# A change to a kernel

A Trainium2 kernel in raw Bass. Each change is traced through the code before it is run; then its result is given, and at the end why.

## The inputs

From the reference program:

~~~python
D_MODEL = 2048
BATCH = 1
SEQ = 256
DEPTH = 1
N_MEM = 256
D_MIX = 2 * D_MODEL
D_SSD = D_MIX // 2
D_SC = D_MIX - D_SSD
SSD_HEADDIM = 64
SSD_HEADS = D_SSD // SSD_HEADDIM
SSD_GROUPS = 4
SSD_STATE = 128
SSD_CONV = 4
SSD_CHUNK = 256
D_XBC = D_SSD + 2 * SSD_GROUPS * SSD_STATE
DT_MIN = 1e-3
DT_MAX = 1e-1
SC_CONV = 3
SC_GROUPS = 16
XA_HEADS = 4
XA_HEADDIM = 128
D_XA = XA_HEADS * XA_HEADDIM
D_FF = ((8 * D_MODEL + 3 * 256 - 1) // (3 * 256)) * 256
NORM_EPS = 1e-5
D_IN_PROJ = D_SSD + D_XBC + SSD_HEADS + 3 * D_SC
IN_SPLITS = [D_SSD,
             D_SSD + D_XBC,
             D_SSD + D_XBC + SSD_HEADS,
             D_SSD + D_XBC + SSD_HEADS + D_SC,
             D_SSD + D_XBC + SSD_HEADS + 2 * D_SC]
D_MIX_2 = D_MODEL
D_POOL = D_MIX_2 // 4
D_HYENA = 3 * D_MIX_2 // 8
D_GMLP = D_MIX_2 - D_POOL - D_HYENA
POOL_WINDOWS = (2, 4, 8, 16)
N_POOL_GROUPS = len(POOL_WINDOWS)
POOL_GROUP_DIM = D_POOL // N_POOL_GROUPS
HYENA_GROUP_DIM = 128
CHUNK = 128
def setup_inputs(seed=0):
    out = dict(first_inputs(seed))
    for name, value in second_inputs(seed + 1).items():
        if name != "x":
            out[name + "_2"] = value
    return out
def setup_inputs(seed=0):
    import zlib
    import numpy as np
    out = dict(_drawn_inputs(seed))
    spreads = {}
    factors = {'ssd_conv_b': 3.171,
     'd_skip': 6.956,
     'ssd_norm': 4.543,
     'sc_norm': 4.616,
     'mem_norm': 8.0,
     'norm_xa': 8.0,
     'norm_ffn': 4.46,
     'pool_b_2': 6.734,
     'hy_short_b_2': 8.0,
     'hy_filt_freq1_2': 8.0,
     'hy_filt_freq2_2': 23.059,
     'gm_ln_g_2': 3.082,
     'gm_ln_b_2': 8.0,
     'ffn_conv_b_2': 5.179,
     'norm_ffn_2': 3.046}
    for name, (base, spread) in spreads.items():
        noise = np.random.default_rng([zlib.crc32(name.encode()), seed]).standard_normal(out[name].shape)
        drawn = base * np.exp(spread * noise) if base else spread * noise
        out[name] = __import__('jax').numpy.asarray(drawn.astype(out[name].dtype))
    for name, factor in factors.items():
        out[name] = (out[name] * factor).astype(out[name].dtype)
    return out
~~~

## The kernel

This version passes the check below. Parts that the changes do not touch are left out, as marked.

~~~python
from collections import deque
import concourse.bass as bass
from concourse import mybir
F32 = mybir.dt.float32
F32R = mybir.dt.float32r
ALU = mybir.AluOpType
ACT = mybir.ActivationFunctionType
AX = mybir.AxisListType
L = 256
D = 2048
KT = 16
FT = 44
# ... lines 13 to 16 left out
NW = 4
# ... lines 18 to 43 left out
A_ATT = dict(kT=0, v=1024)
# ... lines 45 to 51 left out
class Queue:
    def __init__(self, name, sem):
        self.name, self.sem, self.n, self.items = name, sem, 0, []
    def add(self, fn, waits, inc):
        tok = None
# ... lines 57 to 59 left out
        self.items.append((flat(waits), fn, inc))
# ... lines 61 to 82 left out
        self.ap, self.free = ap, []
# ... lines 84 to 86 left out
    def take(self):
        assert self.slots, "no buffer left"
        return self.slots.popleft()
    def give(self, slot, *toks):
        slot.free = flat(toks)
        self.slots.append(slot)
def program(nc, T_):
    sems = []
    def sem(name):
        g = nc.semaphore(name)
        s = g.__enter__()
        sems.append(g)
# ... lines 99 to 126 left out
    def act(fn, *w):
        return q["act"].add(fn, w, True)
    def dve(fn, *w):
        return q["dve"].add(fn, w, True)
    def pool(fn, *w):
        return q["pool"].add(fn, w, True)
# ... lines 133 to 139 left out
    def done():
        return [(x.sem, x.n) for x in q.values() if x.n and x.name != "sp"]
    def P(name, i=0, n=1, p=128):
        return par[0:p, POFF[name] + i:POFF[name] + i + n]
    def a_(off, n, p=128):
        return A[0:p, off:off + n]
    TR = Ring([Tt[:, i * 256:(i + 1) * 256] for i in range(NT)])
# ... lines 147 to 155 left out
    def load_mem(i):
        dma("sp", s_mem[i], memT[:, i * 1024:(i + 1) * 1024], T_["memT"][:, i * 1024:(i + 1) * 1024])
# ... lines 158 to 160 left out
        s.free = [t_pad]
    dve(lambda e: e.tensor_tensor(gg[:, :], P("norm_final", 0, 16), P("norm_mix_2", 0, 16), ALU.mult), t_par)
    def load_x(i):
        dma("sp", s_x[i], hT[:, i * 1024:(i + 1) * 1024], T_["xT"][:, i * 1024:(i + 1) * 1024])
    h = [[None] for _ in range(KT)]
    def hk(k):
        return hT[:, k * 256:(k + 1) * 256]
    def rsqrt(v, y, u, t, vfree=None):
        t1 = act(lambda e: e.activation(u, v, ACT.Sqrt), t, vfree)
        yield
        t2 = dve(lambda e: e.reciprocal(y, u), t1, vfree)
        t3 = dve(lambda e: e.tensor_tensor(u, y, y, ALU.mult), t2)
        t4 = dve(lambda e: e.scalar_tensor_tensor(u, u, -0.5, v, ALU.mult, ALU.mult), t3)
        return dve(lambda e: e.scalar_tensor_tensor(y, u, 1.5, y, ALU.add, ALU.mult), t4)
    def split(items):
        out = []
        for X, k, src, tok, free, *g in items:
            hi = X[:, k * 512:k * 512 + 256]
            sc = g[0] if g else 1.0
            out.append([act(lambda e, hi=hi, src=src, sc=sc: e.activation(hi, src, ACT.Copy, scale=sc), tok, free,
                            t_par if g else None)])
        yield
        for n, (X, k, src, tok, free, *g) in enumerate(items):
# ... lines 184 to 188 left out
            out[n].append(dve(fn, out[n][0], tok, free))
        return out
    root_tok = [None]
    class Norm:
        def __init__(self, n):
            self.n, self.i, self.bank, self.acc, self.atok = n, 0, AUX.take(), None, None
        def pair(self, srcs, scales=(1.0, 1.0)):
            ss = []
            for (src, tok), sc in zip(srcs, scales):
                s = TR.take()
                ss.append((s, act(lambda e, s=s, src=src, sc=sc: e.activation(s.ap, src, ACT.Square, scale=sc), tok, s.free)))
# ... lines 200 to 202 left out
            (s0, t0), (s1, t1) = ss
            if i == self.n - 2:
                root_tok[0] = act(lambda e: e.activation(root[:, :], ones[:, 0:1], ACT.Sqrt), t_ones, root_tok[0])
            if i < self.n - 1:
                t = pool(lambda e: e.tensor_tensor(s0.ap, s0.ap, s1.ap, ALU.add), t0, t1)
# ... lines 208 to 215 left out
            t = dve(lambda e: e.tensor_tensor(s0.ap, s0.ap, s1.ap, ALU.add), t0, t1)
            TR.give(s1, t)
            ps, acc = self.bank.ap[:, 0:256], self.acc
            yield
            t1 = pe(lambda e: e.matmul(ps, ones[:, :], acc.ap, start=True, stop=False), self.atok, t_ones, self.bank.free)
            yield
            self.tok = pe(lambda e: e.matmul(ps, ones[:, :], s0.ap, start=False, stop=True), t)
            TR.give(acc, t1)
            TR.give(s0, self.tok)
        def finish(self, n, eps, keep, kfree=None):
            assert self.i == self.n
            v, u = TR.take(), TR.take()
            ps = self.bank.ap[:, 0:256]
            t = dve(lambda e: e.tensor_scalar(v.ap, ps, 1.0 / n, eps, ALU.mult, ALU.add), self.tok, v.free)
            AUX.give(self.bank, t)
            t = yield from rsqrt(v.ap, keep, u.ap, t, [u.free, kfree])
            TR.give(v, t)
# ... lines 233 to 255 stand in the diff
        for i, g in enumerate(groups):
            units.append(dict(src=W[col, g], g=g, kn=kn, w=w, X=X, post=post if i == n - 1 else None,
                              start=i == 0, stop=i == n - 1, mode=mode, col=col, pre=pre if i == 0 else None))
    s_raw = [sem(f"d_raw{i}") for i in range(NRAW)]
    raw_free = [[] for _ in range(NRAW)]
    w_free = [[] for _ in range(NW)]
# ... lines 262 to 266 left out
    def split_unit(i):
        s, r = i % NW, i % NRAW
        src, hi, lo = raw[:, r * UN:(r + 1) * UN], wh[:, s * UN:(s + 1) * UN], wl[:, s * UN:(s + 1) * UN]
        t1 = act(lambda e: e.activation(hi, src, ACT.Copy), raw_tok[i], w_free[s])
        t2 = dve(lambda e: e.tensor_tensor(lo, src, hi.bitcast(F32), ALU.subtract), t1, w_free[s])
        raw_free[r] = [t1, t2]
        split_tok[i] = [t1, t2]
# ... lines 274 to 276 left out
        before = None
# ... lines 278 to 289 left out
    def advance():
        for c in list(chains):
            if c[2] or c not in chains:
                continue
            c[2] = True
            try:
                next(c[1])
                c[2] = False
            except StopIteration:
                chains.remove(c)
    def finish_chains(name=None):
        while any(name is None or c[0] == name for c in chains):
# ... lines 302 to 307 left out
    def chain(name, gen):
        c = [name, gen, True]
        chains.append(c)
        try:
            next(gen)
            c[2] = False
        except StopIteration:
            chains.remove(c)
    def drain(name=None):
        while any(name is None or c[0] == name for c in tasks):
# ... lines 318 to 322 left out
    def run():
        pair = [0]
        dma("sp", s_par, par[:, :], T_["par"])
# ... lines 326 to 328 left out
        dma("sp", s_id, ident[:, :], T_["ident"])
        start()
        n_split = 0
        for i, u in enumerate(units):
            while n_split < min(2 * i + 1, i + 1 + SPLIT_AHEAD, len(units)):
# ... lines 334 to 341 left out
            if u["pre"]:
                u["pre"]()
            s, w, kn = i % NW, u["w"], u["kn"]
            p = pair[0] % 2
            nb = 2 if w == 256 else 1
            while u["start"] and not all(bank_free[p]):
                advance()
            for kk in range(kn):
                k = u["g"] * kn + kk
                x, xt = u["X"](k)
                for c in range(nb):
                    bank = banks[2 * p + c]
                    st, sp = u["start"] and kk == 0, u["stop"] and kk == kn - 1
                    last = c == nb - 1 and kk == kn - 1
                    wt = [split_tok[i] if kk == 0 and c == 0 else None, xt, bank_free[p][c] if st else None]
                    b0 = s * UN + kk * w
                    if u["mode"] == "A":
                        W1, W2 = wh[:, b0 + 128 * c:b0 + 128 * c + 128], wl[:, b0 + 128 * c:b0 + 128 * c + 128]
                        pe(lambda e, bank=bank, W1=W1, x=x, st=st: e.matmul(bank[:, :], W1, x, start=st, stop=False),
                           *wt, inc=False)
                        t = pe(lambda e, bank=bank, W2=W2, x=x, sp=sp: e.matmul(bank[:, 0:256], W2, x[:, 0:256],
                                                                               start=False, stop=sp), inc=last)
                    else:
                        W1, W2 = wh[:, b0:b0 + 256], wl[:, b0:b0 + 256]
                        xh, xl = x[:, c * 128:c * 128 + 128], x[:, 256 + c * 128:384 + c * 128]
                        for m, (l, r) in enumerate([(xh, W1), (xh, W2), (xl, W1)]):
                            t = pe(lambda e, bank=bank, l=l, r=r, st=st, sp=sp, m=m: e.matmul(
                                bank[:, 0:256], l, r, start=st and m == 0, stop=sp and m == 2),
                                *wt, inc=last and m == 2)
            w_free[s] = [t]
            if u["post"]:
                fr = [[] for _ in range(nb)]
                chain(u["post"].__name__, u["post"]([u["col"] * nb + c for c in range(nb)],
# ... lines 375 to 378 left out
            advance()
            step()
    def X1k(k):
        while x1tok[k] is None:
            advance()
        return X1[:, k * 512:(k + 1) * 512], x1tok[k]
    def XGk(k):
        while xgtok[k % 16] is None:
            advance()
            step()
        return XG[:, (k % 16) * 512:(k % 16 + 1) * 512], xgtok[k % 16]
    x1tok, xgtok = [None] * 16, [None] * 16
    x1free = [[]]
    kT = lambda i: a_(A_ATT["kT"] + 256 * i, 256)
    vv = lambda mt: a_(A_ATT["v"] + 512 * mt, 512)
    kT_tok, v_tok = [None] * 4, []
    scale_buf = [RS[:, 0:256], RS[:, 256:512]]
    scale_n = [0]
    def new_scale():
        scale_n[0] += 1
# ... lines 399 to 412 stand in the diff
            toks[k + i] = out[i]
    def input_norm(src, tok, gain, X, toks, key):
        n = Norm(8)
        for k in range(0, 16 + LAG, 2):
# ... lines 417 to 422 left out
        res[key] = (ap, t, i)
    res = {}
    def use_scale(key):
        rs_now["key"] = key
    memc = a_(A_MEM + 4096, 2)
    def fast(gen, n):
        i = 0
        for _ in gen:
            i += 1
            if i % n == 0:
                yield
    def mem_task():
# ... lines 435 to 440 stand in the diff
                   tok, bk.free, t_id)
        yield
        t = act(lambda e: e.activation(memc, bk.ap[:, 0:256:128], ACT.Copy), t)
        AUX.give(bk, t)
        tm["memc"] = t
        scale_last[i] = scale_last[i] + [t]
    def start_x():
# ... lines 448 to 457 stand in the diff
    def post_v(cts, bks, tok, frs):
        col = cts[0] // 2
        while "memc" not in tm:
            yield
        for mt in range(2):
            t = act(lambda e, mt=mt: e.activation(vv(mt)[:, col * 256:(col + 1) * 256], bks[mt][:, 0:256], ACT.Copy,
                                                  scale=memc[:, mt:mt + 1]), tok, tm["memc"])
            v_tok.append(t)
            frs[mt].append(t)
        yield
    tm = {}
    for c in range(2):
        proj(T_["w_k"], c, range(4), XGk, post_k)
    for c in range(2):
        proj(T_["w_v"], c, range(4), XGk, post_v, mode="B")
# ... lines 473 to 476 left out
    def conv(items, ntap, off, wname, nch, bname=None):
        ts = []
        for src, out, wi, stok, ofree in items:
            b = P(bname, wi) if bname else 0.0
            ts.append(act(lambda e, src=src, out=out, wi=wi, b=b: e.activation(
                out, src[:, off:off + 256], ACT.Identity, scale=P(wname, wi), bias=b), stok, ofree, t_par))
        yield
        for k in range(1, ntap):
            for n, (src, out, wi, stok, ofree) in enumerate(items):
                ts[n] = dve(lambda e, k=k, src=src, out=out, wi=wi: e.scalar_tensor_tensor(
                    out, src[:, off + k:off + k + 256], P(wname, k * nch + wi), out, ALU.mult, ALU.add), ts[n], stok)
        return ts
    am = A_MIX
    Uo, Co, Vo = ([a_(am[n] + 256 * i, 256) for i in range(2)] for n in "UCV")
# ... lines 491 to 503 stand in the diff
                         ts[i], u_tok[i], rr[i].free)
            TR.give(ss[i], ts[i])
        ufree[0] = list(ts)
        yield
        j = cts[0] - 32
        ts = yield from conv([(rr[i].ap, Co[i], j + i, ts[i], cfree[0]) for i in range(2)], 3, 1, "sc_w", 16)
        c_tok[:] = ts
# ... lines 511 to 521 stand in the diff
            TR.give(ss[i], ts[i])
        cfree[0] = list(ts)
        yield
        V, sq, v, u, y = (a_(am[n], 512) for n in ("V", "sq", "n0", "n1", "n2"))
        t = act(lambda e: e.activation(sq, V, ACT.Square), ts, scfree[0])
# ... lines 527 to 534 left out
        tt = [dve(lambda e, i=i: e.scalar_tensor_tensor(Vo[i], Vo[i], P("sc_norm", j + i), y[:, 256 * i:256 * i + 256],
                                                        ALU.mult, ALU.mult), t) for i in range(2)]
        scfree[0] = tt
        out = yield from split([(XG, j + i, Vo[i], tt[i], xgfree[0]) for i in range(2)])
        vfree[0] = out
        for i in range(2):
            xgtok[j + i] = out[i]
    scfree = [None]
    xgfree = [[]]
    def begin_sc():
        begin_mix()
        xgfree[0] = done()
# ... lines 547 to 570 stand in the diff
        t4 = act(lambda e: e.activation(b1, x, ACT.Abs), t3)
        t5 = act(lambda e: e.activation(b1, b1, ACT.Exp, scale=-1.0), t4)
        t14 = act(lambda e: e.activation(al[:, 0:1], P("a_log", p=32), ACT.Exp), t_par)
        yield
# ... lines 575 to 591 left out
        for n, (src, tk) in enumerate([(acs, t17), (b4, t13)]):
# ... lines 593 to 596 left out
        yield
        t = act(lambda e: e.activation(dcol, bk.ap[:, 0:128], ACT.Copy), t)
        AUX.give(bk, t)
        tm["dt"] = t
# ... lines 601 to 610 stand in the diff
            yield
            for i in range(2):
                RR.give(rr[i], ts[i])
                out, ofree = dstf(i0 + i)
                t2 = act(lambda e, i=i, out=out: e.activation(out, ss[i].ap, ACT.Silu), ts[i], ofree)
                TR.give(ss[i], t2)
                tm[("xbc", i0 + i)] = t2
                if i0 + i >= 20:
                    tasks.append(["cb", cb_task(i0 + i - 20), 0])
        return post
    def bc_dst(i):
        o = am["BT"] + 256 * (i - 16)
        return a_(o, 256), None
    def cb_task(g):
# ... lines 625 to 628 left out
        B, C = a_(am["BT"] + 256 * g, 256), a_(am["CT"] + 256 * g, 256)
# ... lines 630 to 633 left out
        t = dve(lambda e: e.tensor_tensor(a_(am["cbm"] + 384 * g, 384), bk.ap[:, 0:384], mask, ALU.mult), t, tm["mask"])
        AUX.give(bk, t)
        tm[("cb", g)] = t
    xsfree, zsfree = [[] for _ in range(8)], [[] for _ in range(8)]
    def XS(j):
        return a_(am["XS"] + 256 * (j % 8), 256)
# ... lines 640 to 648 stand in the diff
            tasks.append([f"ssd{j // 4}", ssd_task(j), 0])
    dfree, mfree, xfree = [None, None], [None, None], [None, None]
    gacc = {}
    def ssd_task(j):
# ... lines 653 to 655 left out
        for st in range(2):
            t1 = pe(lambda e, st=st: e.transpose(tb.ap[:, 128 * st:128 * st + 128], xs[:, 128 * st:128 * st + 128], ident[:, :]),
                    xt, tb.free, t_id)
        for hh in range(2):
            t2 = pe(lambda e, hh=hh: e.matmul(bb.ap[:, 256 * hh:256 * hh + 256],
# ... lines 661 to 663 left out
        xdt = a_(am["xdt"][q_], 256)
        for st in range(2):
# ... lines 666 to 669 left out
            t3 = dve(lambda e, o=o, i0=i0, i1=i1: e.tensor_tensor(o, i0, i1, ALU.mult), t1, tm["dt"], xfree[q_])
        Dd, M = a_(am["D"][q_], 768), a_(am["M"][q_], 768)
        for hh in range(2):
            for st in range(2):
# ... lines 674 to 676 left out
                t4 = act(lambda e, o=o, i0=i0, sc=sc: e.activation(o, i0, ACT.Relu, scale=-1.0, bias=sc),
                         t2, tm["dt"], dfree[q_])
        AUX.give(bb, t4)
        t5 = act(lambda e: e.activation(Dd, Dd, ACT.Exp, scale=-1.0), t4)
        yield
        cb = a_(am["cbm"] + 384 * g, 384)
# ... lines 683 to 699 left out
        t8 = dve(lambda e: e.scalar_tensor_tensor(xs, xs, P("d_skip", j), yo, ALU.mult, ALU.add), t7, t1, t_par)
        AUX.give(tb, t8)
        yield
        t9 = pool(lambda e: e.tensor_tensor(xs, xs, ZS(j), ALU.mult), t8, tm[("z", j)])
        zsfree[j % 8] = [t9]
# ... lines 705 to 708 left out
        while j % 4 and gacc.get("n") != j:
# ... lines 710 to 717 left out
        if j % 4 == 3:
            chain(f"norm{g}", ssd_norm_task(g, gacc["s"], gacc["t"]))
    def ssd_norm_task(g, acc, t):
# ... lines 721 to 724 left out
        v, rs = TR.take(), TR.take()
        t = dve(lambda e: e.tensor_scalar(v.ap, bk.ap[:, 0:256], 1.0 / 512, 1e-5, ALU.mult, ALU.add), t, v.free)
        AUX.give(bk, t)
        rt = yield from rsqrt(v.ap, rs.ap, acc.ap, t, rs.free)
# ... lines 729 to 735 stand in the diff
                  for i in (n0, n0 + 1)]
            out = yield from split([(XG, n0 + i, XS(n0 + i), ts[i], xgfree[0]) for i in range(2)])
            for i in range(2):
                xgtok[n0 + i] = out[i]
                xsfree[(n0 + i) % 8] = out[i]
        TR.give(rs, ts)
    def xs_dst(i):
        drain(f"ssd{i // 4 - 2}")
        finish_chains(f"norm{i // 4 - 2}")
        return XS(i), xsfree[i % 8]
# ... lines 746 to 757 stand in the diff
                if k == 0:
                    cur[0] = Norm(8)
                    x1free[0] = done()
                src, tk = [hk(k), hk(k + 1)], h[k:k + 2]
                if k == 0:
                    x1tok[:] = [None] * 16 if gains else x1tok
                    if key == "fin":
                        cur2[0] = Norm(8)
                if gains:
                    yield from gained(k, src, tk, gains, X1, x1tok, x1free[0])
                yield from cur[0].pair(list(zip(src, tk)))
                if key == "fin":
                    yield from cur2[0].pair(list(zip(src, tk)), [P("norm_final", k), P("norm_final", k + 1)])
                if key == "out":
                    for i in range(2):
                        h[k + i] = act(lambda e, i=i: e.activation(hk(k + i), hk(k + i), ACT.Copy, scale=P("norm_final_2", k + i)),
                                       h[k + i])
                if k == 14:
                    while cur[0].i < 8 or (key == "fin" and cur2[0].i < 8):
                        yield
                    ap, si, fr = new_scale()
                    rt = yield from cur[0].finish(D, eps, ap, fr)
                    if key == "fin":
                        yield from second_norm("norm_final", ap, rt)
                    else:
                        res[key] = (ap, rt, si)
        return post
    def second_norm(gain, r1, rt):
        bank, n2 = cur2[0].bank, cur2[0]
        v, u, y = TR.take(), TR.take(), TR.take()
        t = dve(lambda e: e.scalar_tensor_tensor(v.ap, bank.ap[:, 0:256], 1.0 / D, r1, ALU.mult, ALU.mult), n2.tok, rt, v.free)
        AUX.give(bank, t)
# ... lines 790 to 796 left out
        res["fin"] = (ap, t, si)
        yield
        yield
        for k in range(16):
            h[k] = dve(lambda e, k=k: e.scalar_tensor_tensor(hk(k), hk(k), P(gain, k), r1, ALU.mult, ALU.mult), rt, h[k], x1tok[k])
            if k % 2 == 1:
                yield
        scale_last[1 - si] = h[15]
# ... lines 805 to 844 stand in the diff
    def att_task(hd, t):
        yield
        qT = a_(ax["qT"] + 256 * hd, 256)
        sb = AUX.take()
        for st in range(2):
            t = pe(lambda e, st=st: e.matmul(sb.ap[:, 256 * st:256 * st + 256], qT[:, 128 * st:128 * st + 128], kT(hd),
                                             start=True, stop=True), t, kT_tok[hd], sb.free)
        yield
        Pp, PT = a_(ax["P"] + 512 * hd, 512), a_(ax["PT"] + 512 * hd, 512)
        st_ = a_(ax["st"] + 16 * hd, 16)
        tt = []
        for st in range(2):
            mx, nb, sm, ri = (st_[:, 8 * st + i:8 * st + i + 1] for i in range(4))
            src = sb.ap[:, 256 * st:256 * st + 256]
            o = Pp[:, 256 * st:256 * st + 256]
            ta = dve(lambda e, mx=mx, src=src: e.tensor_reduce(mx, src, AX.X, ALU.max), t, pfree[0])
            tb = dve(lambda e, nb=nb, mx=mx: e.tensor_scalar(nb, mx, -SC, None, ALU.mult), ta)
            tt.append((tb, nb, sm, ri, src, o))
        tq = []
        for tb, nb, sm, ri, src, o in tt:
            tc = act(lambda e, nb=nb, sm=sm, src=src, o=o: e.activation(o, src, ACT.Exp, bias=nb, scale=SC, accum_out=sm),
                     tb, ta)
            td = dve(lambda e, sm=sm, ri=ri: e.reciprocal(ri, sm), tc)
            tq.append(dve(lambda e, o=o, ri=ri: e.tensor_scalar(o, o, ri, None, ALU.mult), td))
# ... lines 869 to 877 left out
        t = act(lambda e: e.activation(PT, pb.ap[:, :], ACT.Copy), t)
# ... lines 879 to 886 left out
        t = act(lambda e: e.activation(s.ap, ob.ap[:, 0:256], ACT.Copy), t, s.free)
        AUX.give(ob, t)
        [xgtok[hd]] = yield from split([(XG, hd, s.ap, t, xgfree[0])])
        TR.give(s, xgtok[hd])
    def pre_q():
        begin("xa")
        pfree[0] = done()
        xgfree[0] = pfree[0]
        xgtok[:] = [None] * 16
    for c in range(2):
        proj(T_["w_q"], c, range(4), X1k, post_q, pre=pre_q if c == 0 else None)
    for c in range(8):
        proj(T_["w_o"], c, [0], XGk, residual((lambda k: P("norm_ffn", k), "ffn", 1e-5)))
# ... lines 900 to 910 left out
    def filter_task(fr):
        F, G, dec, w3, hf = (a_(af[n], w) for n, w in (("F", 1024), ("G", 1024), ("dec", 1536), ("w3", 1536), ("hf", 3072)))
        feat, w1, w2 = a_(af["feat"], 256, 33), a_(af["w1"], 64, 33), a_(af["w2"], 64, 64)
        z, kk, z2 = (a_(af["s"] + 256 * i, 256, 64) for i in range(3))
        K = a_(af["K"], 3840).rearrange("p (m c) -> p m c", m=5)
        dma("sp", s_f1, feat, T_["feat"], fr)
        dma("sp", s_f1, w1, T_["f_w1"], fr)
        dma("sp", s_f1, w2, T_["f_w2"], fr)
        t_f1 = dma("sp", s_f1, w3[0:64, :], T_["f_w3"], fr)
        dma("sp", s_fil, F, T_["dftF"], fr)
        dma("sp", s_fil, G, T_["dftG"], fr)
        t_fil = dma("sp", s_fil, dec, T_["decay"], fr)
        for _ in range(8):
            yield
        bk = AUX.take()
        t = pe(lambda e: e.matmul(bk.ap[0:64, 0:256], w1, feat, start=True, stop=True), t_f1, bk.free)
        yield
        t = dve(lambda e: e.tensor_scalar(z, bk.ap[0:64, 0:256], P("f_b1", p=64), P("f_fr1", p=64), ALU.add, ALU.mult), t, t_par)
# ... lines 929 to 939 stand in the diff
        for st in range(2):
            for c in range(4):
                bk = AUX.take()
                t = pe(lambda e, st=st, c=c, bk=bk: e.matmul(bk.ap[:, 0:384], z2[:, 128 * st:128 * st + 128],
# ... lines 944 to 950 left out
                thf.append(t)
                yield
        tk = {}
        for m in range(4):
            for c in range(2):
# ... lines 956 to 965 left out
                tk[m, c] = act(lambda e, m=m, c=c, bk=bk: e.activation(K[:, m, 384 * c:384 * c + 384], bk.ap[:, 0:384], ACT.Copy), t)
# ... lines 967 to 975 left out
    slot_free = [[] for _ in range(16)]
    SG = [None, None]
    def pre_ffn():
        begin("ffn")
        fr = done()
        for i in range(16):
# ... lines 982 to 990 stand in the diff
            SG[i] = ss[i]
    def product(cts, ss, ts, gate):
        gg = list(SG)
        for i in range(2):
# ... lines 995 to 997 left out
        k = cts[0]
        out = yield from split([(XG, (k + i) % 16, ss[i].ap, ts[i], slot_free[(k + i) % 16]) for i in range(2)])
        for i in range(2):
            xgtok[(k + i) % 16] = out[i]
# ... lines 1002 to 1010 stand in the diff
        def p(cts, bks, tok, frs):
            if cts[1] == 15:
                for k in kts:
                    slot_free[k % 16] = [tok]
# ... lines 1015 to 1017 left out
    def ready(kts):
        def f():
            while not all(k in made for k in kts):
                advance()
        return f
    def ffn(Wg, Wu, Wd, pg, pu, pre, norm):
        chunks = [list(range(8 * c, 8 * c + 8)) for c in range(4)] + [list(range(32, 36)), list(range(36, 44))]
        nextc = 0
        for p in range(FT // 2):
            proj(Wg, p, range(4), X1k, pg, pre=pre if p == 0 else None)
            proj(Wu, p, range(4), X1k, pu)
            done_t = 2 * p
            while nextc < 4 and chunks[nextc][-1] < done_t:
                kts = chunks[nextc]
                for c in range(8):
                    proj(Wd, c, [k // 4 for k in kts[::4]], XGk, after_down(kts, residual()),
                         pre=ready(kts) if c == 0 else None)
                nextc += 1
        kts = chunks[4]
        for c in range(8):
            proj(Wd, c, [8], XGk, after_down(kts, residual()), pre=ready(kts) if c == 0 else None)
        kts = chunks[5]
        for c in range(8):
            proj(Wd, c, [k // 4 for k in kts[::4]], XGk, after_down(kts, residual(norm)), pre=ready(kts) if c == 0 else None)
    ffn(T_["w_gate"], T_["w_up"], T_["w_down"], post_gate, post_up, pre_ffn,
# ... lines 1043 to 1046 left out
    def pre_b2():
        drain_tasks()
        begin("fin")
        fr = done()
        for dst, name in ((a_(ab["IF"], 1024), "dftI"), (a_(ab["ws"], 768), "gm_ws"), (a_(ab["bs"], 768), "gm_bs"),
                          (a_(ab["wp"], 512), "pool_w"), (g_(gb["gain"], 1536), "gm_gb")):
            tm["b2"] = dma("sp", s_b2, dst, T_[name], fr)
        tm["b2free"] = fr
        xgtok[:] = [None] * 16
# ... lines 1056 to 1064 stand in the diff
            RR.give(r, t)
        return ts
    zT = lambda e: a_(ab["z"] + 256 * e, 256)
    ztoks = [None] * 6
# ... lines 1069 to 1073 left out
    def post_hx1(cts, bks, tok, frs):
        e0 = cts[0] - 10
        ss = [TR.take() for _ in "ab"]
        ts = yield from cconv(bks, tok, frs, [(s.ap, s.free) for s in ss], [6 + e0, 7 + e0], "hy_w", "hy_b", 18)
# ... lines 1078 to 1080 left out
        if e0 == 4:
            tasks.append(["hyena", hyena_task(), 0])
    def post_hx0(cts, bks, tok, frs):
        e0 = cts[0] - 4
        x0toks[e0:e0 + 2] = yield from cconv(bks, tok, frs, [(a_(ab["x0"] + 256 * (e0 + i), 256), tm["b2free"]) for i in range(2)],
                                             [e0, e0 + 1], "hy_w", "hy_b", 18)
    def transposes(src, toks, dst, fr):
        out = []
        for st in range(2):
            for c in range(2):
# ... lines 1091 to 1098 left out
                t = act(lambda e, o=o, bk=bk: e.activation(o, bk.ap[:, 0:384], ACT.Copy), t, fr)
                AUX.give(bk, t)
                out.append(t)
        tm["tr"] = out
    def hyena_task():
        K = a_(ab["K"], 3840).rearrange("p (m c) -> p m c", m=5)
        F, IF = a_(ab["F"], 1024), a_(ab["IF"], 1024)
# ... lines 1106 to 1113 left out
        for hf in range(2):
            sl = slice(384 * hf, 384 * hf + 384)
            tf = []
            for m in range(4):
# ... lines 1118 to 1124 left out
                t = act(lambda e, m=m, bk=bk: e.activation(zf[:, m, :], bk.ap[:, 0:384], ACT.Copy), t, zfree)
                AUX.give(bk, t)
                tf.append(t)
# ... lines 1128 to 1130 left out
            for m in range(2):
# ... lines 1132 to 1134 left out
                t1 = dve(lambda e, zr=zr, kr=kr: e.tensor_tensor(ta, zr, kr, ALU.mult), *w)
                t2 = pool(lambda e, zi=zi, ki=ki: e.tensor_tensor(tb, zi, ki, ALU.mult), *w)
                t3 = dve(lambda e, zr=zr, ki=ki: e.tensor_tensor(tc, zr, ki, ALU.mult), *w)
                t4 = pool(lambda e, zi=zi, k2=k2: e.tensor_tensor(zi, zi, k2, ALU.mult), t2, *w)
                yield
                t5 = dve(lambda e, zr=zr: e.tensor_tensor(zr, ta, tb, ALU.subtract), t1, t2, t3)
# ... lines 1141 to 1146 left out
            for i in range(3):
# ... lines 1148 to 1153 left out
                zfree.append(t)
                yield
                t = dve(lambda e, e_=e_, bk=bk: e.scalar_tensor_tensor(zT(e_), zT(e_), P("hy_skip", e_), bk.ap[:, 0:256],
# ... lines 1157 to 1160 left out
    def hyena_out():
        while "zf_done" not in tm:
            yield
        for e0 in (0, 2, 4):
            items = []
            for e_ in (e0, e0 + 1):
                x0 = a_(ab["x0"] + 256 * e_, 256)
                t = dve(lambda e, e_=e_, x0=x0: e.tensor_tensor(x0, x0, zT(e_), ALU.mult), ztoks[e_], x0toks[e_])
                items.append((XG, 4 + e_, x0, t, [tm["zt_done"], tm["zf_done"]]))
            out = yield from split(items)
            xgtok[4 + e0:6 + e0] = out
            yield
# ... lines 1173 to 1182 stand in the diff
            TR.give(ss[i], vgtok[e0 + i])
        if e0 == 4:
            tasks.append(["gmlp", gmlp_task(), 0])
    def gmlp_task():
        vt = g_(gb["vt"], 1536)
        gain, bias = g_(gb["gain"], 768), g_(gb["gain"] + 768, 768)
        ws, bs = a_(ab["ws"], 768), a_(ab["bs"], 768)
# ... lines 1190 to 1193 left out
        for st in range(2):
# ... lines 1195 to 1197 left out
            rr, u, y = (sm.ap[:, 32 * st + 14 + i:32 * st + 15 + i] for i in range(3))
# ... lines 1199 to 1201 left out
            t1 = dve(lambda e, mv=mv, rr=rr: e.tensor_scalar(rr, mv[:, 1:2], 1e-5, None, ALU.add), t)
            t2 = act(lambda e, u=u, rr=rr: e.activation(u, rr, ACT.Sqrt), t1)
            yield
            t2 = dve(lambda e, u=u, y=y: e.reciprocal(y, u), t2)
            t3 = dve(lambda e, u=u, y=y: e.tensor_tensor(u, y, y, ALU.mult), t2)
            t3 = dve(lambda e, u=u, rr=rr: e.scalar_tensor_tensor(u, u, -0.5, rr, ALU.mult, ALU.mult), t3)
# ... lines 1208 to 1212 left out
            tv.append(t6)
# ... lines 1214 to 1216 left out
        for _ in range(3):
# ... lines 1218 to 1232 left out
    def pool_task(g, s, t0, pfr):
        half = 2 ** g
        w = 2 * half
        ce = a_(ab["rc"], 280)
# ... lines 1237 to 1241 left out
        t1 = dve(lambda e: e.tensor_tensor(d.ap[:, 0:8], d.ap[:, 0:8], P("rcnt", 16 * g, 8), ALU.mult), tc)
        t2 = dve(lambda e: e.tensor_tensor(d.ap[:, 248:256], d.ap[:, 248:256], P("rcnt", 16 * g + 8, 8), ALU.mult), tc)
        t3 = dve(lambda e: e.scalar_tensor_tensor(d.ap, d.ap, 1.0 / w, s.ap, ALU.mult, ALU.subtract), t1, t2)
# ... lines 1245 to 1250 left out
        t = pe(lambda e: e.matmul(bk.ap[:, 0:256], a_(ab["wp"] + 128 * g, 128), d.ap, start=True, stop=True), t3, tm["b2"], bk.free)
        yield
        t = dve(lambda e: e.tensor_scalar(d.ap, bk.ap[:, 0:256], P("pool_b", g), P("pool_scale", g), ALU.add, ALU.mult), t)
        AUX.give(bk, t)
        while "gain_done" not in tm:
            yield
        [xgtok[g]] = yield from split([(XG, g, d.ap, t, tm["gain_done"])])
        TR.give(d, xgtok[g])
# ... lines 1259 to 1267 stand in the diff
            tasks.append(["hout", hyena_out(), 0])
        for ct, s, t in zip(cts, ss, ts):
            tasks.append(["pool", pool_task_late(ct, s, t), 0])
        yield
# ... lines 1272 to 1281 stand in the diff
        drain("gmlp")
        ts = [dve(lambda e, i=i: e.tensor_tensor(ss[i].ap, ss[i].ap, vg(e0 + i), ALU.mult), ts[i], vgtok[e0 + i]) for i in range(2)]
        out = yield from split([(XG, 10 + e0 + i, ss[i].ap, ts[i], [tm["vt_done"], tm["zf_done"]]) for i in range(2)])
        for i in range(2):
            xgtok[10 + e0 + i] = out[i]
            TR.give(ss[i], out[i])
    W2 = T_["w_in_2"]
    first = True
    for base, n, post in ((8, 3, post_hv), (5, 3, post_hx1), (14, 3, post_gv), (2, 3, post_hx0), (0, 2, post_pool), (11, 3, post_gu)):
        for c in range(n):
# ... lines 1292 to 1298 stand in the diff
        fr = done()
        for i in range(16):
            slot_free[i] = fr
    def post_gate2(cts, bks, tok, frs):
        ss = [TR.take() for _ in "ab"]
        ts = yield from cconv(bks, tok, frs, [(s.ap, s.free) for s in ss], cts, "fc_w", "fc_b", 88)
# ... lines 1305 to 1308 left out
    def post_val2(cts, bks, tok, frs):
        ss = [TR.take() for _ in "ab"]
        ts = yield from cconv(bks, tok, frs, [(s.ap, s.free) for s in ss], [FT + c for c in cts], "fc_w", "fc_b", 88)
        yield
        yield from product(cts, ss, ts, dve)
    ffn(T_["w_gate_2"], T_["w_val_2"], T_["w_down_2"], post_gate2, post_val2, pre_ffn2,
# ... lines 1315 to 1317 left out
    rs_ap, rt, _ = res["out"]
    s_out = [sem(f"d_out{i}") for i in range(4)]
    outs = []
    for i, eng in ((3, pool), (0, dve), (1, dve), (2, dve)):
        o = hT[:, i * 1024:(i + 1) * 1024]
        o3 = o.rearrange("p (k t) -> p k t", k=4)
        t = eng(lambda e, o3=o3: e.tensor_tensor(o3, o3, rs_ap.unsqueeze(1).to_broadcast([128, 4, 256]), ALU.mult),
                rt, h[4 * i:4 * i + 4])
        outs.append(dma("sp", s_out[i], T_["out"][:, i * 1024:(i + 1) * 1024], o, t))
    with nc.Block() as block:
        @block.sync
        def _(eng):
            for waits, fn, _ in q["sp"].items:
# ... lines 1331 to 1336 left out
        def _(eng):
            q["pe"].play(eng)
        @block.vector
        def _(eng):
            q["dve"].play(eng)
        @block.scalar
        def _(eng):
            q["act"].play(eng)
        @block.gpsimd
        def _(eng):
# ... lines 1347 to 1352 left out
def kernel(**inputs):
# ... lines 1354 to 1358 left out
    I = {k: np.asarray(v) for k, v in inputs.items()}
# ... lines 1360 to 1397 left out
    P = {
# ... lines 1399 to 1444 left out
    T_ = {k: nc.dram_tensor(f"in_{k}", v.shape, mybir.dt.from_np(v.dtype), kind="ExternalInput").ap() for k, v in arr.items()}
    T_["out"] = nc.dram_tensor("out_0", (128, 4096), F32, kind="ExternalOutput").ap()
# ... lines 1447 to 1450 left out
~~~

## The check

Each version is built for the chip and then run in the instruction-level simulator with its race detector on. The run must end, and the outputs must be finite and agree with the reference within bounds. A version can fail by a data race, a semaphore race, a deadlock, NaN or inf, wrong values, a read of memory that it has not written, or a refusal by the build. The simulator fills memory that was never written with NaN and refuses most reads of bytes that still belong to an earlier tile.

## Change 1, to the kernel above

~~~diff
--- before.py
+++ after.py
@@ -233,23 +233,25 @@
             TR.give(u, t)
             return t
     rs_now = {}
-    def evac(pairs, tok, frees, scaled=True):
+    def evac(pairs, tok, frees):
+        key = rs_now["key"]
         ts = []
         for (bank, out, ofree), fr in zip(pairs, frees):
             tmp = TR.take()
             ts.append((tmp, act(lambda e, tmp=tmp, bank=bank: e.activation(tmp.ap, bank[:, 256:512], ACT.Copy), tok, tmp.free)))
-        res = []
+        out_t = []
         for (bank, out, ofree), fr, (tmp, t) in zip(pairs, frees, ts):
             t = dve(lambda e, tmp=tmp, bank=bank, out=out: e.tensor_tensor(out, bank[:, 0:256], tmp.ap, ALU.add), t, ofree)
             TR.give(tmp, t)
             fr.append(t)
-            res.append(t)
-        if scaled:
-            rs, rt, ri = scale()
-            for n, (bank, out, ofree) in enumerate(pairs):
-                res[n] = dve(lambda e, out=out: e.tensor_tensor(out, out, rs, ALU.mult), res[n], rt)
-            scale_last[ri] = res
-        return res
+            out_t.append(t)
+        while key not in res:
+            yield
+        rs, rt, ri = res[key]
+        for n, (bank, out, ofree) in enumerate(pairs):
+            out_t[n] = dve(lambda e, out=out: e.tensor_tensor(out, out, rs, ALU.mult), out_t[n], rt)
+        scale_last[ri] = out_t
+        return out_t
     units = []
     def proj(W, col, groups, X, post, w=256, kn=UK, mode="A", pre=None):
         n = len(groups)
@@ -399,14 +401,6 @@
         i = scale_n[0] % 2
         return scale_buf[i], i, scale_last[i]
     scale_last = [[], []]
-    def scale_ready():
-        key = rs_now["key"]
-        while key not in res:
-            yield
-    def scale():
-        while rs_now["key"] not in res:
-            advance()
-        return res[rs_now["key"]]
     def gained(k, src, tok, gain, X, toks, free):
         out = yield from split([(X, k + i, src[i], tok[i], free, gain(k + i)) for i in range(2)])
         for i in range(2):
@@ -435,6 +429,8 @@
         yield from input_norm(lambda k: memT[:, k * 256:(k + 1) * 256], t_mem, lambda k: P("mem_norm", k), XG, xgtok, "mem")
         ap, tok, i = res["mem"]
         yield
+        yield
+        yield
         bk = AUX.take()
         for st in range(2):
             t = pe(lambda e, st=st: e.transpose(bk.ap[:, 128 * st:128 * st + 128], ap[:, 128 * st:128 * st + 128], ident[:, :]),
@@ -448,10 +444,9 @@
         chain("n1", fast(input_norm(hk, t_x, lambda k: P("norm_mix", k), X1, x1tok, "x"), 2))
     def start():
         use_scale("mem")
-        chain("mem", fast(mem_task(), 3))
+        chain("mem", fast(mem_task(), 2))
     def post_k(cts, bks, tok, frs):
-        yield from scale_ready()
-        r = evac([(b, kT(ct), None) for ct, b in zip(cts, bks)], tok, frs)
+        r = yield from evac([(b, kT(ct), None) for ct, b in zip(cts, bks)], tok, frs)
         for ct, t in zip(cts, r):
             kT_tok[ct] = t
         yield
@@ -491,13 +486,11 @@
     cfree, vfree, ufree = [None], [None], [None]
     u_tok, c_tok = [None, None], [None, None]
     def post_u(cts, bks, tok, frs):
-        yield from scale_ready()
-        u_tok[:] = evac([(b, Uo[i], ufree[0]) for i, b in enumerate(bks)], tok, frs)
+        u_tok[:] = yield from evac([(b, Uo[i], ufree[0]) for i, b in enumerate(bks)], tok, frs)
         yield
     def post_c(cts, bks, tok, frs):
-        yield from scale_ready()
         ss, rr = [TR.take() for _ in "ab"], [RR.take() for _ in "ab"]
-        ts = evac([(b, s.ap, s.free) for b, s in zip(bks, ss)], tok, frs)
+        ts = yield from evac([(b, s.ap, s.free) for b, s in zip(bks, ss)], tok, frs)
         yield
         for i in range(2):
             ts[i] = pool(lambda e, i=i: e.tensor_tensor(rr[i].ap[:, 3:259], ss[i].ap, Uo[i], ALU.mult),
@@ -511,11 +504,10 @@
         for r, t in zip(rr, ts):
             RR.give(r, t)
     def post_b(cts, bks, tok, frs):
-        yield from scale_ready()
         j = cts[0] - 16
         finish_chains("post_c")
         ss = [TR.take() for _ in "ab"]
-        ts = evac([(b, s.ap, s.free) for b, s in zip(bks, ss)], tok, frs)
+        ts = yield from evac([(b, s.ap, s.free) for b, s in zip(bks, ss)], tok, frs)
         yield
         for i in range(2):
             ts[i] = pool(lambda e, i=i: e.tensor_tensor(Vo[i], ss[i].ap, Co[i], ALU.mult), ts[i], c_tok[i], vfree[0])
@@ -547,24 +539,22 @@
         scfree[0] = xgfree[0]
         ufree[0] = xgfree[0]
         xgtok[:] = [None] * 16
-    for j in range(8):
-        proj(T_["w_sc"], j, range(4), X1k, post_u, pre=begin_sc if j == 0 else None)
-        proj(T_["w_sc"], 16 + j, range(4), X1k, post_c)
-        proj(T_["w_sc"], 8 + j, range(4), X1k, post_b)
     mask = a_(am["mask"], 384)
     s_mask = sem("d_mask")
     dtb = [a_(am["dtb"] + 256 * i, 256, 32) for i in range(8)]
     dcol = a_(am["dcol"], 128)
     acs = dtb[7]
     def post_dt(cts, bks, tok, frs):
-        yield from scale_ready()
         bank, fr = bks[0], frs[0]
         ps = [bank[0:32, 0:256], bank[0:32, 256:512]]
         x, b1, b2, b3, b4, al, b6 = dtb[:7]
         t1 = act(lambda e: e.activation(b1, ps[1], ACT.Copy), tok)
         t2 = dve(lambda e: e.tensor_tensor(x, ps[0], b1, ALU.add), t1)
         fr.append(t2)
-        rs, rt, _ = scale()
+        key = rs_now["key"]
+        while key not in res:
+            yield
+        rs, rt, _ = res[key]
         t2 = dve(lambda e: e.tensor_tensor(x, x, rs[0:32, :], ALU.mult), t2, rt)
         t3 = dve(lambda e: e.tensor_scalar(x, x, P("dt_bias", p=32), None, ALU.add), t2, t_par)
         yield
@@ -601,10 +591,9 @@
         tm["acs"] = t17
     def post_xbc(dstf):
         def post(cts, bks, tok, frs):
-            yield from scale_ready()
             i0 = cts[0] - 16
             rr = [RR.take() for _ in "ab"]
-            ts = evac([(b, r.ap[:, 3:259], r.free) for b, r in zip(bks, rr)], tok, frs)
+            ts = yield from evac([(b, r.ap[:, 3:259], r.free) for b, r in zip(bks, rr)], tok, frs)
             yield
             ss = [TR.take() for _ in "ab"]
             ts = yield from conv([(rr[i].ap, ss[i].ap, i0 + i, ts[i], ss[i].free) for i in range(2)], 4, 0, "conv_w", 24, "conv_b")
@@ -640,9 +629,8 @@
     def ZS(j):
         return a_(am["ZS"] + 256 * (j % 8), 256)
     def post_z(cts, bks, tok, frs):
-        yield from scale_ready()
         drain(f"ssd{cts[0] // 4 - 2}")
-        r = evac([(b, ZS(j), zsfree[j % 8]) for j, b in zip(cts, bks)], tok, frs)
+        r = yield from evac([(b, ZS(j), zsfree[j % 8]) for j, b in zip(cts, bks)], tok, frs)
         yield
         for j, t in zip(cts, r):
             tm[("z", j)] = act(lambda e, j=j: e.activation(ZS(j), ZS(j), ACT.Silu), t)
@@ -729,7 +717,7 @@
         TR.give(acc, rt)
         TR.give(v, rt)
         yield
-        while "osc" not in tm:
+        while ("osc", g // 2) not in tm:
             yield
         for n0 in (4 * g, 4 * g + 2):
             ts = [dve(lambda e, i=i: e.scalar_tensor_tensor(XS(i), XS(i), P("ssd_norm", i), rs.ap, ALU.mult, ALU.mult), rt)
@@ -746,12 +734,21 @@
     def residual(norm=None):
         def post(cts, bks, tok, frs):
             k = cts[0]
-            for o in (0, 256):
+            if norm and k == 14:
+                for o in (0, 256):
+                    for i, b in enumerate(bks):
+                        h[k + i] = dve(lambda e, i=i, b=b, o=o: e.tensor_tensor(hk(k + i), hk(k + i), b[:, o:o + 256], ALU.add),
+                                       tok, h[k + i])
+                for i in range(2):
+                    frs[i].append(h[k + i])
+            else:
                 for i, b in enumerate(bks):
-                    h[k + i] = dve(lambda e, i=i, b=b, o=o: e.tensor_tensor(hk(k + i), hk(k + i), b[:, o:o + 256], ALU.add),
-                                   tok, h[k + i])
-            for i in range(2):
-                frs[i].append(h[k + i])
+                    s = TR.take()
+                    t1 = act(lambda e, s=s, b=b: e.activation(s.ap, b[:, 256:512], ACT.Copy), tok, s.free)
+                    t2 = dve(lambda e, i=i, b=b: e.tensor_tensor(hk(k + i), hk(k + i), b[:, 0:256], ALU.add), tok, h[k + i])
+                    h[k + i] = pool(lambda e, i=i, s=s: e.tensor_tensor(hk(k + i), hk(k + i), s.ap, ALU.add), t1, t2)
+                    TR.give(s, h[k + i])
+                    frs[i] += [t1, t2]
             yield
             if norm:
                 gains, key, eps = norm
@@ -805,40 +802,47 @@
     cur, cur2 = [None], [None]
     def begin(key):
         use_scale(key)
+    proj(T_["w_dt"], 0, range(2), X1k, post_dt, w=128, kn=8, pre=begin_sc)
+    for j in range(8):
+        proj(T_["w_sc"], j, range(4), X1k, post_u)
+        proj(T_["w_sc"], 16 + j, range(4), X1k, post_c)
+        proj(T_["w_sc"], 8 + j, range(4), X1k, post_b)
     def pre_bc():
         tm["mask"] = dma("sp", s_mask, mask, T_["mask"])
-    proj(T_["w_dt"], 0, range(2), X1k, post_dt, w=128, kn=8, pre=pre_bc)
     for c in range(4):
-        proj(T_["w_zx"], 16 + c, range(4), X1k, post_xbc(bc_dst))
+        proj(T_["w_zx"], 16 + c, range(4), X1k, post_xbc(bc_dst), pre=pre_bc if c == 0 else None)
     def pre_ssd():
         finish_chains()
         fr = done()
         dfree[:] = mfree[:] = xfree[:] = [fr] * 2
         for i in range(8):
             xsfree[i] = zsfree[i] = fr
-    def pre_third():
-        xgfree[0] = done()
-        xgtok[:] = [None] * 16
-        tm["osc"] = True
+    def pre_half(i):
+        def f():
+            xgfree[0] = done()
+            xgtok[8 * i:8 * i + 8] = [None] * 8
+            tm["osc", i] = True
+        return f
     for g in range(4):
         for c in range(2):
             proj(T_["w_zx"], 8 + 2 * g + c, range(4), X1k, post_xbc(xs_dst),
-                 pre=pre_ssd if g == c == 0 else pre_third if g == 2 and c == 0 else None)
+                 pre=pre_ssd if g == c == 0 else pre_half(0) if g == 2 and c == 0 else None)
         for c in range(2):
             proj(T_["w_zx"], 2 * g + c, range(4), X1k, post_z)
         if g == 1:
             for c in range(8):
-                proj(T_["w_osc"], c, range(4), XGk, residual())
+                proj(T_["w_osc"], c, [0, 1], XGk, residual())
     for c in range(8):
-        proj(T_["w_ossd"], c, range(2), XGk, residual())
+        proj(T_["w_osc"], c, [2, 3], XGk, residual())
+    for c in range(8):
+        proj(T_["w_ossd"], c, [0, 1], XGk, residual(), pre=pre_half(1) if c == 0 else None)
     for c in range(8):
         proj(T_["w_ossd"], c, [2, 3], XGk, residual((lambda k: P("norm_xa", k), "xa", 1e-5)))
     ax = A_XA
     SC = 128.0 ** -0.5
     pfree = [[]]
     def post_q(cts, bks, tok, frs):
-        yield from scale_ready()
-        r = evac([(b, a_(ax["qT"] + 256 * ct, 256), pfree[0]) for ct, b in zip(cts, bks)], tok, frs)
+        r = yield from evac([(b, a_(ax["qT"] + 256 * ct, 256), pfree[0]) for ct, b in zip(cts, bks)], tok, frs)
         yield
         for ct, t in zip(cts, r):
             chain("att", att_task(ct, t))
@@ -929,11 +933,13 @@
         t = sine(z, kk, t)
         yield
         yield
+        yield
         t = pe(lambda e: e.matmul(bk.ap[0:64, 0:256], w2, z, start=True, stop=True), t)
         yield
         t = dve(lambda e: e.tensor_scalar(z2, bk.ap[0:64, 0:256], P("f_b2", p=64), P("f_fr2", p=64), ALU.add, ALU.mult), t)
         AUX.give(bk, t)
         tz = sine(z2, kk, t)
+        yield
         yield
         yield
         thf = []
@@ -982,9 +988,8 @@
             slot_free[i] = fr
         tasks.append(["filter", filter_task(fr), 0])
     def post_gate(cts, bks, tok, frs):
-        yield from scale_ready()
         ss = [TR.take() for _ in "ab"]
-        ts = evac([(b, s.ap, s.free) for b, s in zip(bks, ss)], tok, frs)
+        ts = yield from evac([(b, s.ap, s.free) for b, s in zip(bks, ss)], tok, frs)
         yield
         for i in range(2):
             g_tok[i] = act(lambda e, i=i: e.activation(ss[i].ap, ss[i].ap, ACT.Silu), ts[i])
@@ -1002,9 +1007,8 @@
             made.add(k + i)
             TR.give(ss[i], out[i])
     def post_up(cts, bks, tok, frs):
-        yield from scale_ready()
         ss = [TR.take() for _ in "ab"]
-        ts = evac([(b, s.ap, s.free) for b, s in zip(bks, ss)], tok, frs)
+        ts = yield from evac([(b, s.ap, s.free) for b, s in zip(bks, ss)], tok, frs)
         yield
         yield from product(cts, ss, ts, dve)
     def after_down(kts, post):
@@ -1056,9 +1060,8 @@
     def drain_tasks():
         drain()
     def cconv(bks, tok, frs, outs, wis, wname, bname, nch):
-        yield from scale_ready()
         rr = [RR.take() for _ in "ab"]
-        ts = evac([(b, r.ap[:, 3:259], r.free) for b, r in zip(bks, rr)], tok, frs)
+        ts = yield from evac([(b, r.ap[:, 3:259], r.free) for b, r in zip(bks, rr)], tok, frs)
         yield
         ts = yield from conv([(rr[i].ap, outs[i][0], wis[i], ts[i], outs[i][1]) for i in range(2)], 3, 2, wname, nch, bname)
         for r, t in zip(rr, ts):
@@ -1173,10 +1176,9 @@
     vg = lambda e: a_(ab["vg"] + 256 * e, 256)
     vgtok = [None] * 6
     def post_gv(cts, bks, tok, frs):
-        yield from scale_ready()
         e0 = cts[0] - 28
         ss = [TR.take() for _ in "ab"]
-        ts = evac([(b, s.ap, s.free) for b, s in zip(bks, ss)], tok, frs)
+        ts = yield from evac([(b, s.ap, s.free) for b, s in zip(bks, ss)], tok, frs)
         yield
         for i in range(2):
             vgtok[e0 + i] = act(lambda e, i=i: e.activation(vg(e0 + i), ss[i].ap, ACT.Gelu_apprx_tanh), ts[i], tm["b2free"])
@@ -1259,9 +1261,8 @@
     pf = [None]
     cones = [a_(ab["rc"] + 288, 256), None]
     def post_pool(cts, bks, tok, frs):
-        yield from scale_ready()
         ss = [TR.take() for _ in "ab"]
-        ts = evac([(b, s.ap, s.free) for b, s in zip(bks, ss)], tok, frs)
+        ts = yield from evac([(b, s.ap, s.free) for b, s in zip(bks, ss)], tok, frs)
         if cts[0] == 0:
             pf[0] = tm["b2free"]
             cones[1] = dve(lambda e: e.memset(cones[0], 1.0), pf[0])
@@ -1272,10 +1273,9 @@
     def pool_task_late(ct, s, t):
         yield from pool_task(ct, s, t, pf[0])
     def post_gu(cts, bks, tok, frs):
-        yield from scale_ready()
         e0 = cts[0] - 22
         ss = [TR.take() for _ in "ab"]
-        ts = evac([(b, s.ap, s.free) for b, s in zip(bks, ss)], tok, frs)
+        ts = yield from evac([(b, s.ap, s.free) for b, s in zip(bks, ss)], tok, frs)
         yield
         ts = [act(lambda e, i=i: e.activation(ss[i].ap, ss[i].ap, ACT.Gelu_apprx_tanh), ts[i]) for i in range(2)]
         yield
@@ -1292,7 +1292,9 @@
             proj(W2, base + c, range(4), X1k, post, pre=pre_b2 if first else None)
             first = False
     for c in range(8):
-        proj(T_["w_out_2"], c, range(4), XGk, residual((lambda k: P("norm_ffn_2", k), "ffn2", 1e-6)))
+        proj(T_["w_out_2"], c, [0, 1], XGk, residual())
+    for c in range(8):
+        proj(T_["w_out_2"], c, [2, 3], XGk, residual((lambda k: P("norm_ffn_2", k), "ffn2", 1e-6)))
     def pre_ffn2():
         begin("ffn2")
         made.clear()
~~~

### Trace

1. Hunks in order.
- `evac` becomes a generator: it captures `key`, drains the banks, then waits for `res[key]` before the scale multiply (TR slots, banks, `scale_last`).
- `scale_ready` and `scale` are removed.
- `mem_task` gains two yields and the pace `fast(..., 2)` (AUX bank, `memc`).
- `post_k`, `post_u`, `post_c`, `post_b` use `yield from evac`, so TR and RR slots are taken before the scale wait.
- The `w_sc` loop moves; `post_dt` waits inline for `res[key]`.
- `post_xbc` and `post_z` use `yield from evac`.
- `ssd_norm_task` waits on `("osc", g // 2)`.
- `residual` gets a new branch: `act` copies `b[:, 256:512]`, `dve` adds `b[:, 0:256]`, `pool` adds the two (main banks, `hk`, one TR slot, `frs`).
- Projection order: `w_dt` first with `begin_sc`, mask DMA on the first `w_zx` unit, `pre_half`, `w_osc` split into `[0, 1]` and `[2, 3]` (XG slots, `xgtok`).
- `post_q`, `post_gate`, `post_up`, `cconv`, `post_gv`, `post_pool`, `post_gu` use `yield from evac`; the filter task gains yields.
- `w_out_2` is split into two passes.

2. First use of `evac`, in `post_k`. Are the two reads of one bank ordered? `act` copies `bank[:, 256:512]` into `tmp` after `tok`; `dve` reads `bank[:, 0:256]` with waits `t, ofree`, where `t` is that copy's token. The `dve` add on bank 0 can overlap only the `act` copy on bank 1, a different bank. The wait on `t` closes this, and `fr.append(t)` releases the bank after both reads.

3. The scale wait. `key` is captured when the generator first runs, inside `chain` right after the unit's last matmul, so it is the key in force for that projection. `fr.append(t)` now comes before the wait, so the banks are released early and `while u["start"] and not all(bank_free[p])` ends sooner. The multiply on `out` waits on `out_t[n]` and `rt`. The tokens are complete.

4. Slots taken earlier. Can TR or RR run dry while several posts sit in the scale wait? Each waiting `post_c` holds 2 TR and 2 RR slots. `NT` and the RR size are left out, so the count cannot be formed; `assert self.slots, "no buffer left"` remains a possible build failure.

5. Order of `post_u` and `post_c`. If both wait on one key, `advance` walks `chains` in insertion order: `post_u` resumes first and sets `u_tok`, while `post_c` has a further `yield` before it reads `u_tok[i]`. The token is set in time.

6. `post_dt` first. `b1` and `x` are written with only `tok` and `t1` as waits. Is `dtb` still in use by attention data? `kT` and `v` occupy offsets 0 to 2047 of `A`; `am["dtb"]` is left out. Lines for `begin_mix` are left out too, so the key in force at this post is not shown. The bank reads are chained: `t2` waits on `t1`. `scale_last` is not updated here, as before, but later `evac` calls on the same key run on `dve` afterwards and set it.

7. XG halves. `w_osc` groups `[0, 1]` read k = 0 to 7 after g = 1. `pre_half(0)` at g = 2, c = 0 takes `done()`, which includes the last PE token, and clears `xgtok[0:8]`. Norm tasks g = 0, 1 write XG 0 to 7 behind `xgfree[0]`. `w_osc` groups `[2, 3]` read k = 8 to 15, whose `xgtok` still hold the short-conv tokens. `pre_half(1)` then clears `xgtok[8:16]` and releases norm tasks 2 and 3. Does an earlier `finish_chains` spin on an unset flag? `xs_dst` at g = 2 finishes `norm0` (flag set by that unit's `pre`), at g = 3 `norm1` (same flag). `norm2` and `norm3` are not finished before `pre_half(1)`. No spin follows from these lines.

8. The new `residual` branch, first trip: `w_osc`, c = 0, `cts = [0, 1]`, mode "A". `W1` writes `bank[:, :]` (512 fp32, one whole 2 KiB bank) and `W2` accumulates into `bank[:, 0:256]`; `tok` is the last matmul of the unit. For i = 0:
`t1 = act(... e.activation(s.ap, b[:, 256:512], ACT.Copy), tok, s.free)`
`t2 = dve(... e.tensor_tensor(hk(k + i), hk(k + i), b[:, 0:256], ALU.add), tok, h[k + i])`
Both read bank `b` on all 128 partitions, all four quadrants. Operands are legal: `t2` has one PSUM input and the `pool` add touches SBUF only.

9. Does anything order `t1` and `t2`? `t1` waits on `tok` (PE) and `s.free`, the tokens of an earlier user of the slot, recorded before `t2` exists. `t2` waits on `tok` and `h[0]`; on the first trip it is the token of the `x` load, on later trips it is the `pool` token of the previous pass. Neither list holds the other's token. The `pool(..., t1, t2)` that joins them comes after both. ScalarE and VectorE are released by the same PE increment and read one bank unordered.

10. Is read against read harmless? The Trainium skill, "PSUM — Partial Sum Buffer", states that two different engines on one bank and quadrant at once raise `PSUM_COLLISION`, ScalarE read with VectorE read included, and also for disjoint columns of the bank; colliding readers mostly get wrong data. The removed lines did both halves on `dve` alone, so no second engine touched the bank. `evac` avoids the conflict through its wait on `t`; this branch has no such wait. The suspicion follows through to a PSUM bank conflict.

11. Other trips. i = 1 repeats the pair on the second bank. A middle trip, `w_ossd` c = 3 (`k` = 6), takes the same branch, as do all `w_o`, `w_down` and `w_out_2` posts except the one with `norm and k == 14`, which keeps both reads on `dve`. The `hk` chain itself is ordered: `t2` after `h[k + i]`, `pool` after `t2`, the next pass after the `pool` token. Bank reuse is ordered by `frs[i] += [t1, t2]`, slot reuse by `TR.give(s, h[k + i])`.

12. Remaining places. The mask DMA carries no wait in either version; it is now issued after the short-conv units as before, and its region is left out. `w_out_2` pass `[0, 1]` adds k = 0 to 7 with `residual()`, pass `[2, 3]` adds k = 8 to 15 and runs the norm, so the sum is whole. The added yields in `mem_task` and the filter task change trace order only; waits travel in tokens.

13. Weighing. The missing order of step 9 is in the waits on every schedule and is first met at the first `w_osc` post. A ring running dry at build (step 4) or an overlap in `dtb` (step 6) would come earlier, but both rest on unseen constants and are only possible. The forecast is a data race: ScalarE and VectorE reading one PSUM bank with nothing ordering them.

Verdict before the run: it fails with a data race (chance of passing: 22 in 100).

### Result

The version failed with a data race.

~~~text
PsumBankConflict: PSUM bank conflict (core 0): DVE READ(ps2) and the earlier Activation READ(ps2) both use PSUM bank 2, partitions 0-31, and nothing orders them: the earlier instruction is Activation instruction #451 and engine DVE is only synchronized with Activation instructions through #450.
Prior Instruction I-27342 : ACT Activation wait:S[s_pe]>=229 out=[dt.float32@T_61_set+512:[[3328, 128], [1, 256]]] in=[dt.float32@ps2_set+256:[[512, 128], [1, 256]], 0, 1, 0] func=ActivationFunctionType.Copy  update:S[s_act]++1
Current Instruction I-21378 : DVE TensorTensor wait:S[s_pe]>=229 out=[dt.float32@hT_49_set:[[4096, 128], [1, 256]]] in=[dt.float32@hT_49_set:[[4096, 128], [1, 256]], dt.float32@ps2_set:[[512, 128], [1, 256]]] op=AluOpType.add  update:S[s_dve]++1
~~~

## Trying a fix

Steps 8 to 10 found this fault: Activation #451 is `t1` reading ps2 from column 256, the DVE add is `t2` reading ps2 from 0, both released by s_pe 229. The repair must supply `t1` among `t2`'s waits; `evac` and `post_dt` already have that order.

~~~diff
--- before.py
+++ after.py
@@ -746,5 +746,5 @@
                     s = TR.take()
                     t1 = act(lambda e, s=s, b=b: e.activation(s.ap, b[:, 256:512], ACT.Copy), tok, s.free)
-                    t2 = dve(lambda e, i=i, b=b: e.tensor_tensor(hk(k + i), hk(k + i), b[:, 0:256], ALU.add), tok, h[k + i])
+                    t2 = dve(lambda e, i=i, b=b: e.tensor_tensor(hk(k + i), hk(k + i), b[:, 0:256], ALU.add), t1, tok, h[k + i])
                     h[k + i] = pool(lambda e, i=i, s=s: e.tensor_tensor(hk(k + i), hk(k + i), s.ap, ALU.add), t1, t2)
                     TR.give(s, h[k + i])
~~~

With `t1` in its waits, the DVE add starts only after the ScalarE copy of the same bank has finished. No cycle arises, since `t1` waits only on `tok` and earlier users of its slot. The build already completed, so no ring ran dry and the slot count is unchanged. What stays open is a fault hidden behind this one, likely in the reordered `w_dt` buffers or the XG halves, whose offsets are left out. Chance of passing: 77 in 100.

The patched version passed the check.

The run confirms that the one added wait is enough for the whole check to pass; the patched version was not run on a chip. The patch cures the fault. The try says that the repair must put `t1` among the waits of `t2`; that is one way, and a wait of `t1` on `t2` would order the two reads as well. `tok` beside `t1` is redundant, since `t1` already waits on it. What is given up is the overlap of the two reads of one bank; the copy for i = 1 may still overlap the add for i = 0. The split over three engines stays.

## Why change 1 failed

The deciding rule comes from the Trainium skill, "PSUM — Partial Sum Buffer": two engines on one bank and quadrant at once raise `PSUM_COLLISION`, read against read and disjoint columns included. In the earlier `residual` both halves were read on `dve` alone, so no second engine touched the bank.

On a chip the fault does harm: by that page the run ends with status 1004 and colliding readers mostly get wrong data whenever the two reads overlap.

The trace in hindsight. The trace's forecast was right. Step 9 decided it by comparing the wait lists of `t1` and `t2`, and step 10 supplied the read-against-read rule. One side remark of step 9, repeated in step 11, says too much: on later trips `h[k + i]` is not always the `pool` token, since the branch `norm and k == 14` leaves a `dve` token in `h[14]` and `h[15]`, and `second_norm` leaves `dve` tokens in all of `h`. The conclusion stands, because none of these is the token of the `act` copy `t1`.

The result settles step 4, since the build ended without the ring assertion. The run of the patched version settles step 6 as far as the simulator goes, since it passes with the same `post_dt`. Steps 4, 6 and 12 rested on left-out lines (`NT`, `am["dtb"]`, `begin_mix`, the mask region) and said so; step 7 also depended on the partly unprinted bodies of `finish_chains` and `drain`.

To carry over. When a change splits the evacuation of one PSUM bank between ScalarE and VectorE, check that waits, direct or through other instructions, order one read after the other wherever the two touch the same 32-partition quadrant; a shared wait on the matmul token and disjoint columns do not keep two such reads apart.
